# Two hybrid transformer blocks with attention, pooling, state-space and feed-forward layers

A Trainium2 kernel in raw Bass, and a series of changes to it. Each change is traced through the code, then its result is given.

Most layers start with a `norm`: the tensor engine transposes 128-column tiles of the activations into `ps`, the scalar engine copies them, with the gain where there is one, into `xT_hi`, and the vector engine writes the remainder to `xT_lo`. Weights stream through a ring of three `raw` buffers and are split into `w_hi` and `w_lo`, and `product` sums three matmuls of these halves into `ps`. The 1024-wide results gather in `dn`, which is `ps` banks 4 to 7, and the vector engine adds those of the layers in `XU` to the residual `X`, through `post` or `add_to_x`, with an increment of `x_ready` per token half. Ordering between engines is by hand-written semaphores: `xt_ps`, `xt_hi` and `xt_lo` count transposed tiles, `resid` and `unit_used` count weight units, and `kts` turns a norm's name and tile into a running count.

## The inputs

The reference program's inputs, by name, type and shape:

~~~text
x: float32 [1, 256, 1024]
positions: int32 [1, 256]
ffn1_pre: float32 [1, 1024]
ffn1_w_gu: float32 [1, 1024, 5632]
ffn1_w_down: float32 [1, 2816, 1024]
ffn1_post: float32 [1, 1024]
mix_pre: float32 [1, 1024]
w_in: float32 [1, 1024, 1280]
w_pool: float32 [1, 4, 128, 128]
pool_scale: float32 [1, 512]
sinks: float32 [1, 8]
g_pool: float32 [1, 512]
g_attn: float32 [1, 512]
w_out: float32 [1, 1024, 1024]
mix_post: float32 [1, 1024]
ffn2_pre: float32 [1, 1024]
ffn2_w_gu: float32 [1, 1024, 5632]
ffn2_w_down: float32 [1, 2816, 1024]
ffn2_post: float32 [1, 1024]
mem_2: float32 [1, 256, 1024]
positions_2: int32 [1, 256]
norm_mix_w_2: float32 [1, 1024]
w_in_2: float32 [1, 1024, 3760]
ssd_conv_w_2: float32 [1, 4, 2048]
ssd_conv_b_2: float32 [1, 2048]
ssd_dt_bias_2: float32 [1, 16]
ssd_a_log_2: float32 [1, 16]
ssd_d_2: float32 [1, 16]
ssd_norm_w_2: float32 [1, 1024]
mla_q_norm_w_2: float32 [1, 384]
mla_w_q_up_2: float32 [1, 384, 1536]
mla_kv_norm_w_2: float32 [1, 256]
mla_w_kv_up_2: float32 [1, 256, 2048]
w_out_2: float32 [1, 2048, 1024]
norm_memx_w_2: float32 [1, 1024]
norm_mem_w_2: float32 [1, 1024]
w_mem_q_2: float32 [1, 1024, 1024]
w_mem_k_2: float32 [1, 1024, 1024]
w_mem_v_2: float32 [1, 1024, 1024]
w_mem_o_2: float32 [1, 1024, 1024]
norm_ffn_w_2: float32 [1, 1024]
w_ffn_up_2: float32 [1, 1024, 5632]
ffn_conv_w_2: float32 [1, 3, 5632]
ffn_conv_b_2: float32 [1, 5632]
w_ffn_down_2: float32 [1, 2816, 1024]
norm_final_w_2: float32 [1024]
~~~

## The kernel

This version passes the check below. Parts that the changes do not touch are left out, as marked.

~~~python
from contextlib import ExitStack
import numpy as np
import concourse.bass as bass
from concourse import mybir
F32 = mybir.dt.float32
F32R = mybir.dt.float32r
BF16 = mybir.dt.bfloat16
I32 = mybir.dt.int32
ACT = mybir.ActivationFunctionType
ALU = mybir.AluOpType
AX = mybir.AxisListType
P = 128
TT = 2
S = TT * P
D = 1024
KT = D // P
DFF = 2816
EPS = 1e-6
NEG = -1e30
POOL_WINDOWS = (2, 4, 8, 16)
PW = 512
HEADS, HD = 8, 64
THETA1, ROT1 = 500000.0, 16
SH, SP_, SG, SN = 16, 64, 4, 128
THETA2, ROT2 = 10000.0, 32
MH, NOPE, ROPE, MV = 16, 64, 32, 64
QK = NOPE + ROPE
QR, KVR = 384, 256
IN2 = 3760
XBC0, TAIL0 = 1024, 3072
TAILW = IN2 - TAIL0
T_DT, T_Q, T_KV, T_KR = 0, 16, 16 + QR, 16 + QR + KVR
MEMH, MEMD = 4, 256
FC = 256
NCH = DFF // FC
RING = 3
UW = 2048
LAYERS = [("f0", 3 * NCH), ("win", 5), ("wout", 4), ("f1", 3 * NCH), ("in2", 15), ("out_ssd", 4),
# ... lines 39 to 44 left out
UNITS = _n
NORMS = [("f0", (1024,)), ("win", (1024,)), ("wout", (512, 512)), ("f1", (1024,)), ("in2", (1024,)),
         ("out_ssd", (256,) * 4), ("mla", (QR, KVR)), ("out_mla", None), ("mk", (1024,)),
         ("mq", (1024,)), ("mo", None), ("f2", (1024,))]
NIDX = {n: i for i, (n, _) in enumerate(NORMS)}
SCALE_FIRST = ("wout", "out_ssd", "mk", "mq")
GROUPS = [("swa", g, (1, 2), 4, HD) for g in range(2)] + [("mla", g, (1, 2), 4, MV) for g in range(4)] \
# ... lines 52 to 60 left out
ROW_TILES = [_at[0], _at[1], 128, 48]
COL_AT = [0, ROW_TILES[0], ROW_TILES[0] + ROW_TILES[1], ROW_TILES[0] + ROW_TILES[1] + 128]
NCOLS = COL_AT[3] + 48
COL_F0 = NCOLS
FCONV = COL_AT[2]
GAIN = {"f0": "ffn1_pre", "win": "mix_pre", "wout": "g_pool", "f1": "ffn2_pre", "in2": "norm_mix_w_2",
        "out_ssd": "ssd_norm_w_2", "mla": "mla_q_norm_w_2", "mk": "norm_mem_w_2", "mq": "norm_memx_w_2",
        "f2": "norm_ffn_w_2"}
def col(name):
    if name == "ffn1_pre":
        return COL_F0
    t, r, _ = ROWS[name]
    return COL_AT[t] + r
C_ID, C_TRI, C_GT, C_BAND, C_MASK, C_FREQ = 0, 128, 256, 384, 384 + 4 * 384, 384 + 4 * 384 + 256
NFREQ = ROT1 // 2 + ROT2 // 2
C_N = C_FREQ + NFREQ
# ... lines 77 to 100 left out
def two_blocks(nc, a, consts, mla_rows, out):
    with ExitStack() as ctx:
        def sb(name, shape, dt=F32):
            return ctx.enter_context(nc.sbuf_tensor(name, shape, dt))
        def sem(name):
            return ctx.enter_context(nc.semaphore(name))
# ... lines 107 to 109 left out
        X = sb("X", [P, TT, D])
# ... lines 111 to 130 left out
        NA = TT * NFREQ
# ... lines 132 to 191 left out
        PROB = {"swa": (9728, 12800, 1536), "mla": (0, 3072, 1536), "mem": (12288, 14336, 1024)}
        def prob(gi):
            at, _, n = PROB[GROUPS[gi][0]]
            return view(at + gi % 2 * n, n)
        def prob_T(gi):
            _, at, n = PROB[GROUPS[gi][0]]
            return view(at + gi % 2 * n, n)
        ps = ctx.enter_context(nc.psum_tensor("ps", [P, 8, 512], F32))
        dn = ps[:, 4:8, :].rearrange("p (t h) n -> p t (h n)", t=TT)
        def banks(b, n):
            return ps[:, b:b + n, :].rearrange("p b n -> p (b n)")
# ... lines 203 to 206 left out
        def bc(ap, n):
            return ap.unsqueeze(ap.ndim).broadcast_to(list(ap.shape) + [n])
        def bh(ap, n):
            return ap.unsqueeze(1).broadcast_to([ap.shape[0], n] + list(ap.shape[1:]))
# ... lines 211 to 241 left out
        (m_act, m_dve, m3_ps, m3_act, m3_dve) = map(sem, ("m_act", "m_dve", "m3_ps", "m3_act", "m3_dve"))
        (act_step, dve_step, pool_step) = map(sem, ("act_step", "dve_step", "pool_step"))
        def kt_of(name):
            parts = dict(NORMS)[name]
            return -(-sum(parts) // P) if parts else KT
        def kts(name, k=0):
            i = NIDX[name]
            return sum(kt_of(n) for n, _ in NORMS[:i]) + k
        REAL = [n for n, p in NORMS if p]
        def parts_done(name):
            return sum(TT * len(dict(NORMS)[n]) for n in REAL[:REAL.index(name) + 1])
        END = {name: U0[name] + n for name, n in LAYERS}
        XU = ["f0", "wout", "f1", "out_ssd", "out_mla", "mo", "f2"]
        POST = ["f0", "wout", "f1", "final"]
        POST_SCALE = {"f0": 2.0, "wout": 1.0, "f1": 2.0, "final": 1.0}
        XS_OF = {"f0": 0, "win": 1, "f1": 2, "in2": 3, "mq": 5, "f2": 6}
        def width(u):
            if u == U0["in2"] + 10:
                return 8 * (IN2 - 3584)
            if U0["qup"] <= u < U0["kvup"]:
                return 3 * 512
            return UW
        mem_parts = {"f0": [X], "win": [X], "f1": [X], "in2": [X], "mq": [X], "f2": [X], "mk": [mem_x],
                     "wout": [pool_y, o1], "out_ssd": [y_ssd[:, :, g * 256:(g + 1) * 256] for g in range(4)],
                     "mla": [tail[:, :, T_Q:T_Q + QR], tail[:, :, T_KV:T_KV + KVR]]}
        IN2_CHUNKS = [2, 3, 4, 5, 6, 7, 0, 1]
        def in2_unit0(n):
            return U0["in2"] + (2 * n if n <= 5 else 2 * n - 1)
        block = ctx.enter_context(nc.Block())
        @block.sync
        def _(sp):
            def load(k, dst_src, c=0):
                if not isinstance(c, int) or k + 3 * c >= RING:
                    sp.wait_ge(resid, 3 * c + (k - RING + 1))
                for dst, src in dst_src:
                    sp.dma_start(dst, src).then_inc(weights_in[k % RING], 16)
            def rows_by_cols(k, w, row_tile, nk, c0, n):
                src = w.rearrange("(k p) n -> p k n", p=P)
                dst = raw[k % RING][:, 0:nk * n].rearrange("p (k n) -> p k n", k=nk)
                h = (nk + 1) // 2
                return [(dst[:, 0:h], src[:, row_tile:row_tile + h, c0:c0 + n]),
                        (dst[:, h:nk], src[:, row_tile + h:row_tile + nk, c0:c0 + n])]
            def gate_up(k, w, half, c):
                src = w.rearrange("(k p) (g n) -> p k g n", p=P, g=2)
                dst = raw[k % RING][:, :].rearrange("p (k g n) -> p k g n", k=4, g=2)
                return [(dst[:, :, g], src[:, 4 * half:4 * half + 4, g, bass.ds(c * FC, FC)]) for g in range(2)]
            def down(k, w, c):
                src = w.rearrange("(c k p) n -> c k p n", k=2, p=P)
                dst = raw[k % RING][:, :].rearrange("p (k n) -> p k n", k=2)
                rows_ = w.rearrange("(c p) n -> p c n", p=P)
                return [(dst[:, j], rows_[:, bass.ds(2 * c + j, 1), :].rearrange("p c n -> p (c n)")) for j in range(2)]
            def feed_forward(name, gu, dw):
                u = U0[name]
                load(u, gate_up(u, gu, 0, 0))
                load(u + 1, gate_up(u + 1, gu, 1, 0))
                load(u + 2, gate_up(u + 2, gu, 0, 1))
                load(u + 3, gate_up(u + 3, gu, 1, 1))
                load(u + 4, down(u + 4, dw, 0))
                with sp.Fori(0, NCH - 2) as j:
                    load(u + 5, gate_up(u + 5, gu, 0, j + 2), j)
                    load(u + 6, gate_up(u + 6, gu, 1, j + 2), j)
                    load(u + 7, down(u + 7, dw, j + 1), j)
                k = u + 3 * NCH - 1
                load(k, down(k, dw, NCH - 1))
            def two_row_tiles(name, w, first=0):
                for i in range(4):
                    k = U0[name] + i
                    load(k, rows_by_cols(k, w, first + 2 * i, 2, 0, D))
# ... lines 310 to 340 left out
            for t in range(TT):
                sp.wait_ge(x_ready, 2 * len(XU) + t + 1)
                sp.dma_start(out[0].rearrange("(t p) n -> p t n", p=P)[:, t, :], xs[:, t, :]).then_inc(out_written, 16)
            sp.wait_ge(out_written, 16 * TT)
        @block.scalar
        def _(act):
            steps_n = [0]
            def link(ins):
                steps_n[0] += 1
                ins.then_inc(act_step, 1)
                act.wait_ge(act_step, steps_n[0])
            act.dma_start(cst[:, 0:P], consts[:, 0:P]).then_inc(ident_in, 16)
            act.dma_start(rows_f0[:, :], a["ffn1_pre"][0].rearrange("(r n) -> r n", n=P)).then_inc(ident_in, 16)
            def split(k, c=0):
                if isinstance(c, int) and k + 3 * c >= UNITS:
# ... lines 356 to 358 left out
                if not isinstance(c, int) or k + 3 * c >= RING:
                    act.wait_ge(unit_used, 3 * c + (k - RING + 1))
                act.activation(w_hi[k % RING][:, 0:n], raw[k % RING][:, 0:n], ACT.Copy).then_inc(rounded, 1)
            def norm(name):
                parts = dict(NORMS)[name]
                if parts:
                    if name in XS_OF and XS_OF[name]:
                        act.wait_ge(x_ready, 2 * XS_OF[name])
                    elif name == "f0":
                        for t in range(TT):
                            act.wait_ge(x_in[t], 16)
                    for i, src in enumerate(mem_parts[name]):
                        n, at = parts[i], sum(parts[:i])
                        for t in range(TT):
                            act.activation(xs[:, t, at:at + n], src[:, t, :], ACT.Square, scale=float(n) ** -0.5,
                                           accum_out=ssq[:, t, i:i + 1]).then_inc(ssq_done, 1)
                for k in range(kt_of(name)):
                    act.wait_ge(xt_ps, kts(name, min(k // 2 * 2 + 2, kt_of(name))))
                    src = ps[:, k // 2, k % 2 * S:k % 2 * S + S]
                    if parts:
                        g = col(GAIN[name]) + k
                        act.activation(xT_hi[:, k, :], src, ACT.Copy, scale=cols[:, g:g + 1]).then_inc(xt_hi, 1)
                    else:
                        act.activation(xT_hi[:, k, :], src, ACT.Copy).then_inc(xt_hi, 1)
            def post(name):
                i = POST.index(name)
                src = X if name == "final" else dn
                for t in range(TT):
                    if name == "final":
                        act.wait_ge(x_ready, 2 * len(XU) - 1 + t)
                    elif t == 0:
                        act.wait_ge(unit_used, END[name])
# ... lines 391 to 396 left out
            def rstd_is(name):
                act.wait_ge(rstd_done, REAL.index(name) + 1)
            def chunk(f, conv, k, c, peeled):
                j = c if peeled is None else 0
                fc = f * NCH + (peeled if peeled is not None else 2)
                split(k + 2, j)
                split(k + 3, j)
                for t in range(TT):
                    if t == 0:
                        act.wait_ge(gu_ps, j + (fc + 1))
                    else:
                        act.wait_ge(unit_used, 3 * j + (k + 2))
                    if conv:
                        act.activation(act_in[:, t, :], ps[:, t, :], ACT.Copy, scale=rstd[:, t, 0:1]).then_inc(u_ready, 1)
                    else:
                        act.activation(silu_g[:, t, :], ps[:, t, 0:FC], ACT.Silu, scale=rstd[:, t, 0:1]).then_inc(silu_done, 1)
                if peeled != 0:
                    split(k + 4, j)
                if conv:
                    n = fc - 2 * NCH
                    act.wait_ge(uT_ps, j + (n + 1))
                    act.wait_ge(taps_ready, j + (n + 1))
                    for q in range(4):
                        act.activation(conv_y[:, q, :], ps[:, 2 + q // 2, q % 2 * S:q % 2 * S + S], ACT.Identity,
                                       bias=conv_now[:, 6 + q // 2, q % 2:q % 2 + 1],
                                       scale=conv_now[:, 4 + q // 2, q % 2:q % 2 + 1]).then_inc(tap2, 1)
                    act.wait_ge(tap0, 4 * j + (4 * n + 4))
                    act.activation(silu_g[:, :, :], conv_y[:, 0:2, :], ACT.Silu).then_inc(conv_silu, 1)
                    act.wait_ge(conv_s, j + (n + 1))
                    act.activation(hT_hi[:, :, :], act_s[:, :, :], ACT.Copy).then_inc(hT_hi_done, 1)
                else:
                    act.wait_ge(hT_ps, j + (fc + 1))
                    act.activation(hT_hi[:, :, :].rearrange("p a b -> p (a b)"), ps[:, 2, :],
                                   ACT.Copy).then_inc(hT_hi_done, 1)
            def feed_forward(f, conv):
                name = f"f{f}"
                u = U0[name]
                if f == 0:
                    act.wait_ge(cols_ps, 1)
                    act.activation(cols[:, COL_F0:COL_F0 + KT], ps[:, 7, 0:KT], ACT.Copy).then_inc(cols_ready, 1)
                    act.wait_ge(cols_ready, 1)
                norm(name)
                if f == 0:
                    split(0)
                    split(1)
                rstd_is(name)
                chunk(f, conv, u, 0, 0)
                chunk(f, conv, u + 2, 0, 1)
                if f == 0:
                    act.wait_ge(cols_ps, 2)
                    act.activation(cols[:, 0:NCOLS], ps[:, 3, 0:NCOLS], ACT.Copy).then_inc(cols_ready, 1)
                    act.wait_ge(ang_ready, 1)
                    act.activation(trig[:, :, :, :], ang[:, :, :, :], ACT.Sin).then_inc(trig_ready, 1)
                    act.wait_ge(cols_ready, 2)
                with act.Fori(0, NCH - 3) as j:
                    chunk(f, conv, u + 5, j, None)
                chunk(f, conv, u + 3 * NCH - 4, 0, NCH - 1)
                split(u + 3 * NCH + 1)
            def dense(name, units):
                for i in range(units):
                    split(U0[name] + i + 2)
            def exps(gi):
# ... lines 459 to 464 left out
                for t in range(TT):
# ... lines 466 to 476 left out
                    else:
                        last.then_inc(p_ready, 1)
            def attention(first, n):
                exps(first)
                for gi in range(first + 1, first + n):
                    exps(gi)
# ... lines 483 to 486 left out
            for n in range(3):
                for i in range(2 if n < 2 else 1):
                    split(U0["win"] + 2 * n + i + 2)
                act.wait_ge(unit_used, min(U0["win"] + 2 * n + 2, END["win"]))
                w = 512 if n < 2 else 256
                act.activation(z1[:, 0, 512 * n:512 * n + w], ps[:, 2 * n, 0:w], ACT.Copy,
                               scale=rstd[:, 0, 0:1]).then_inc(z1_act, 1)
            act.wait_ge(dT_ps, 1)
            act.activation(dT[:, :, :].rearrange("p a b -> p (a b)"), banks(6, 2), ACT.Copy).then_inc(dT_ready, 1)
            act.wait_ge(qT1_ps, 1)
            act.activation(qT1[:, :, :].rearrange("p a b -> p (a b)"), banks(2, 2), ACT.Copy).then_inc(qT1_ready, 1)
            attention(0, 2)
            act.wait_ge(o_ready, 2)
# ... lines 500 to 507 left out
            for n, c in enumerate(IN2_CHUNKS):
                for i in range(1 if c == 7 else 2):
                    split(in2_unit0(n) + i + 2)
                act.wait_ge(unit_used, in2_unit0(n) + (1 if c == 7 else 2))
                b = n % 2 * 2
                if n < 4:
# ... lines 514 to 544 left out
            for t in range(TT):
                act.activation(xs_tok[:, t, :], dn[:, t, :], ACT.Copy).then_inc(xs_tok_ready, 1)
            act.wait_ge(cum_ps, 1)
            act.activation(sm[:, 8, :], ps[:, 3, 384:416], ACT.Exp).then_inc(cum_exp, 1)
# ... lines 549 to 560 left out
            for i in range(3):
                split(U0["qup"] + i + 2)
                act.wait_ge(unit_used, U0["qup"] + i + 1)
                act.activation(q_tok[:, 0, :, :].rearrange("p a b -> p (a b)")[:, 512 * i:512 * i + 512],
                               ps[:, 2 * i, :], ACT.Copy, scale=rstd[:, 0, 0:1]).then_inc(q2_act, 1)
            for s in range(4):
                if s % 2 == 0:
# ... lines 568 to 574 left out
                act.activation(v_tok[:, 0, 256 * s:256 * s + 256].rearrange("p (h n) -> p h n", h=4), kv[:, :, NOPE:],
                               ACT.Copy, scale=rstd[:, 0, 1:2]).then_inc(kv_act, 1)
            for j in range(0, 16, 2):
                act.wait_ge(mT_ps, j + 1)
                dst = qT2 if j < 8 else kT2
                act.activation(dst[0:QK, 2 * (j % 8):2 * (j % 8) + 2, :], ps[0:QK, j % 8, :].rearrange("p (a b) -> p a b", a=2),
                               ACT.Copy).then_inc(mT_act, 1)
            attention(2, 4)
            norm("out_mla")
# ... lines 584 to 587 left out
            act.wait_ge(unit_used, END["mk"])
            act.activation(m_tok[:, 0, :], dn[:, 0, :], ACT.Copy).then_inc(m_act, 1)
            act.wait_ge(m3_ps, 1)
            act.activation(kT3[:, 0:4, :].rearrange("p a b -> p (a b)"), banks(0, 2), ACT.Copy).then_inc(m3_act, 1)
            dense("mv", 4)
            act.wait_ge(unit_used, END["mv"])
            act.activation(v3[:, 0, :], dn[:, 0, :], ACT.Copy).then_inc(m_act, 1)
            norm("mq")
            dense("mq", 4)
            act.wait_ge(unit_used, END["mq"])
            act.activation(m_tok[:, 0, :], dn[:, 0, :], ACT.Copy).then_inc(m_act, 1)
            act.wait_ge(m3_ps, 2)
            act.activation(qT3[:, 0:4, :].rearrange("p a b -> p (a b)"), banks(0, 2), ACT.Copy).then_inc(m3_act, 1)
            attention(6, 2)
            norm("mo")
# ... lines 603 to 606 left out
        def _(pool):
            steps_n = [0]
            def link(ins):
                steps_n[0] += 1
                ins.then_inc(pool_step, 1)
                pool.wait_ge(pool_step, steps_n[0])
            def load_gain(i):
                name = ["ffn1_post", "mix_post", "ffn2_post", "norm_final_w_2"][i]
                src = a[name] if name == "norm_final_w_2" else a[name][0]
                pool.dma_start(gain_row[:, :], src.partition_broadcast(P)).then_inc(gain_in, 16)
            def norm(name):
                n = len(dict(NORMS)[name])
                pool.wait_ge(ssq_done, parts_done(name))
                link(nc.gpsimd.tensor_scalar(rstd[:, :, 0:n], ssq[:, :, 0:n], EPS, None, ALU.add))
                nc.gpsimd.tensor_tensor(rstd[:, :, 0:n], rstd[:, :, 0:n],
                                        neg_half[:, 0:TT * n].rearrange("p (t n) -> p t n", t=TT),
                                        ALU.pow).then_inc(rstd_done, 1)
            def post(name):
# ... lines 625 to 629 left out
                if i < 3:
                    pool.wait_ge(x_ready, 2 * XU.index(name) + 2)
                    load_gain(i + 1)
            nc.gpsimd.memset(neg_half[:, :], -0.5).then_inc(half_ready, 1)
# ... lines 634 to 663 left out
            def step_rows(i):
                if i >= 4:
                    pool.wait_ge(dm_ps, i - 3)
                t, g = i // SG, i % SG
                nc.gpsimd.tensor_tensor(steps[:, 4 * g:4 * g + 4, :], bh(tri, 4), bc(adt[:, t, 4 * g:4 * g + 4], P),
                                        ALU.mult).then_inc(steps_ready, 1)
# ... lines 670 to 688 left out
            pool.dma_start(kT2[QK:QK + 2, :, :].rearrange("p a b -> p (a b)"), mla_rows[1]).then_inc(mask_rows_in, 16)
            pool.wait_ge(x_ready, 2 * XU.index("out_mla") + 2)
            for t in range(TT):
                pool.dma_start(mem_x[:, t, :], a["mem_2"][0].rearrange("(t p) n -> p t n", p=P)[:, t, :]).then_inc(mem_in, 16)
# ... lines 693 to 696 left out
            def taps(c, n):
                nc.gpsimd.tensor_copy(conv_now[:, :, :], fcols[:, :, bass.ds(n, 2)]).then_inc(taps_ready, 1)
# ... lines 699 to 704 left out
        def _(dve):
            steps_n = [0]
            def link(ins):
                steps_n[0] += 1
                ins.then_inc(dve_step, 1)
                dve.wait_ge(dve_step, steps_n[0])
            TTn = nc.vector.tensor_tensor
            STT = nc.vector.scalar_tensor_tensor
            def scale_rows(dst, src, factor):
                return nc.vector.tensor_scalar(dst, src, factor, None, ALU.mult)
# ... lines 715 to 721 left out
            def rstd_is(name):
                dve.wait_ge(rstd_done, REAL.index(name) + 1)
            def norm(name):
                parts = dict(NORMS)[name]
                if name in SCALE_FIRST:
                    rstd_is(name)
                    at = 0
                    for i, src in enumerate(mem_parts[name]):
                        for t in range(TT):
                            last = nc.vector.tensor_scalar(xs[:, t, at:at + parts[i]], src[:, t, :], rstd[:, t, i:i + 1],
                                                           None, ALU.mult)
                        at += parts[i]
                    last.then_inc(scaled, 1)
                for k in range(kt_of(name)):
                    dve.wait_ge(xt_hi, kts(name, min(k // 2 * 2 + 2, kt_of(name))))
                    src = ps[:, k // 2, k % 2 * S:k % 2 * S + S]
                    hi = xT_hi[:, k, :].bitcast(F32)
                    if parts:
                        g = col(GAIN[name]) + k
                        STT(out=xT_lo[:, k, :], in0=src, scalar=cols[:, g:g + 1], in1=hi, op0=ALU.mult,
                            op1=ALU.subtract).then_inc(xt_lo, 1)
                    else:
                        TTn(xT_lo[:, k, :], src, hi, ALU.subtract).then_inc(xt_lo, 1)
            def post(name):
                i = POST.index(name)
                dve.wait_ge(gain_in, 16 * (i + 1))
                dve.wait_ge(unit_used, END[name])
                for t in (1, 0):
# ... lines 750 to 754 left out
                for t in range(TT):
                    STT(out=X[:, t, :], in0=xs[:, t, :], scalar=post_rstd[:, t:t + 1], in1=X[:, t, :], op0=ALU.mult,
                        op1=ALU.add).then_inc(x_ready, 1)
            def add_to_x(name):
                dve.wait_ge(unit_used, END[name])
                for t in range(TT):
                    TTn(X[:, t, :], dn[:, t, :], X[:, t, :], ALU.add).then_inc(x_ready, 1)
            def chunk(f, conv, k, c, peeled):
                j = c if peeled is None else 0
                fc = f * NCH + (peeled if peeled is not None else 2)
                split(k + 2, j)
                split(k + 3, j)
                if not conv:
                    for t in range(TT):
                        dve.wait_ge(silu_done, 2 * j + (2 * fc + t + 1))
                        STT(out=act_s[:, t, :], in0=ps[:, t, FC:2 * FC], scalar=rstd[:, t, 0:1], in1=silu_g[:, t, :],
                            op0=ALU.mult, op1=ALU.mult).then_inc(s_ready, 1)
                if peeled != 0:
                    split(k + 4, j)
                if conv:
                    n = fc - 2 * NCH
                    for tap, first_done in ((1, tap2), (0, tap1)):
                        back = 2 - tap
                        for q in range(4):
                            dve.wait_ge(first_done, 4 * j + (4 * n + (q // 2 * 2 + 1 if tap == 1 else q) + 1))
                            src = ps[:, 2 + q // 2, q % 2 * S:q % 2 * S + S]
                            STT(out=conv_y[:, q, back:S], in0=src[:, 0:S - back],
                                scalar=conv_now[:, 2 * tap + q // 2, q % 2:q % 2 + 1], in1=conv_y[:, q, back:S],
                                op0=ALU.mult, op1=ALU.add).then_inc(tap1 if tap == 1 else tap0, 1)
                    dve.wait_ge(conv_silu, j + (n + 1))
                    TTn(act_s[:, :, :], silu_g[:, :, :], conv_y[:, 2:4, :], ALU.mult).then_inc(conv_s, 1)
                    dve.wait_ge(hT_hi_done, j + (fc + 1))
                    TTn(hT_lo[:, :, :], act_s[:, :, :], hT_hi[:, :, :].bitcast(F32), ALU.subtract).then_inc(hT_lo_done, 1)
                else:
                    dve.wait_ge(hT_hi_done, j + (fc + 1))
                    TTn(hT_lo[:, :, :].rearrange("p a b -> p (a b)"), ps[:, 2, :],
                        hT_hi[:, :, :].rearrange("p a b -> p (a b)").bitcast(F32), ALU.subtract).then_inc(hT_lo_done, 1)
            n1 = ROT1 // 2
            def angles():
# ... lines 794 to 804 left out
                NA = TT * NFREQ
# ... lines 806 to 822 left out
            def feed_forward(f, conv):
                name = f"f{f}"
                u = U0[name]
                if f == 0:
                    dve.wait_ge(cols_ready, 1)
                norm(name)
                if f == 0:
                    split(0)
                    split(1)
                rstd_is(name)
                chunk(f, conv, u, 0, 0)
                if f == 0:
                    angles()
                chunk(f, conv, u + 2, 0, 1)
                if f == 0:
                    dve.wait_ge(cols_ready, 2)
                with dve.Fori(0, NCH - 3) as j:
                    chunk(f, conv, u + 5, j, None)
                chunk(f, conv, u + 3 * NCH - 4, 0, NCH - 1)
                split(u + 3 * NCH + 1)
            def dense(name, units):
                for i in range(units):
                    split(U0[name] + i + 2)
# ... lines 846 to 870 left out
            def attn_out(gi):
# ... lines 872 to 884 left out
                last.then_inc(o_ready, 1)
            def attention(first, n):
                row_max(first)
                for gi in range(first, first + n):
                    if gi + 1 < first + n:
                        row_max(gi + 1)
                    prob_T_out(gi)
                    attn_out(gi)
            def rope(dst, src, half, sin, cos, tmp):
                (d1, d2), (s1, s2) = dst, src
                TTn(tmp[0], s1, cos, ALU.mult)
# ... lines 896 to 904 left out
            for n in range(3):
                for i in range(2 if n < 2 else 1):
                    split(U0["win"] + 2 * n + i + 2)
                dve.wait_ge(unit_used, min(U0["win"] + 2 * n + 2, END["win"]))
                w = 512 if n < 2 else 256
                scale_rows(z1[:, 1, 512 * n:512 * n + w], ps[:, 2 * n + 1, 0:w], rstd[:, 1, 0:1]).then_inc(z1_dve, 1)
# ... lines 911 to 940 left out
            for n, c in enumerate(IN2_CHUNKS):
# ... lines 942 to 944 left out
                if n <= 5:
                    dve.wait_ge(unit_used, in2_unit0(n) + (1 if c == 7 else 2))
                if n < 4:
                    if n >= 2:
# ... lines 949 to 1081 left out
            for t in range(TT):
                STT(out=xs[:, t, :], in0=X[:, t, :], scalar=post_rstd[:, t:t + 1], in1=gain_row[:, :],
                    op0=ALU.mult, op1=ALU.mult).then_inc(x_ready, 1)
        @block.tensor
        def _(pe):
            def product(out_, lhs, rhs, first, last):
                (lh, ll), (rh, rl) = lhs, rhs
                pe.matmul(out_, lh, rh, start=first, stop=False)
                pe.matmul(out_, lh, rl, start=False, stop=False)
                return pe.matmul(out_, ll, rh, start=False, stop=last)
            def xT(k, t):
                return xT_hi[:, k, t * P:t * P + P], xT_lo[:, k, t * P:t * P + P]
            def wt(k, at, n):
                return w_hi[k % RING][:, at:at + n], w_lo[k % RING][:, at:at + n]
            def norm(name):
                if name in SCALE_FIRST:
                    pe.wait_ge(scaled, SCALE_FIRST.index(name) + 1)
                src = {"out_mla": o2, "mo": o3, "mla": tail[:, :, T_Q:T_Q + QR + KVR]}.get(name, xs if name in SCALE_FIRST else X)
                for t in range(TT):
                    if name in XS_OF and src is X:
                        if XS_OF[name]:
                            pe.wait_ge(x_ready, 2 * XS_OF[name] - 1 + t)
                        else:
                            pe.wait_ge(x_in[t], 16)
                    for k in range(kt_of(name)):
                        ins = pe.transpose(ps[:, k // 2, k % 2 * S + t * P:k % 2 * S + t * P + P],
                                           src[:, t, k * P:k * P + P], ident)
                        if t == 1:
                            ins.then_inc(xt_ps, 1)
                pe.wait_ge(xt_lo, kts(name, kt_of(name)))
            def by_rows(name, i):
                k = U0[name] + i
                pe.wait_ge(resid, k + 1)
                for r in range(2):
                    for t in range(TT):
                        for h in range(2):
                            last = product(dn[:, t, 512 * h:512 * h + 512], xT(2 * i + r, t),
                                           wt(k, 1024 * r + 512 * h, 512), i == 0 and r == 0, i == 3 and r == 1)
                last.then_inc(unit_used, 1)
            def to_1024(name):
                for i in range(4):
                    by_rows(name, i)
            def chunk(k, b, n=512):
                for half in range(2):
                    pe.wait_ge(resid, k + half + 1)
                    for t in range(TT):
                        for r in range(4):
                            last = product(ps[:, b + t, 0:n], xT(4 * half + r, t), wt(k + half, n * r, n),
                                           half == 0 and r == 0, half == 1 and r == 3)
                    last.then_inc(unit_used, 1)
            def narrow(k, b, nk, at, n, stride, end=True):
                pe.wait_ge(resid, k + 1)
                for t in range(TT):
                    for r in range(nk):
                        last = product(ps[:, (b + t) % 8, 0:n], xT(r, t), wt(k, stride * r + at, n), r == 0, r == nk - 1)
                return last
            def gate_up(k, j):
                for half in range(2):
                    pe.wait_ge(resid, 3 * j + (k + half + 1))
                    for t in range(TT):
                        for r in range(4):
                            last = product(ps[:, t, :], xT(4 * half + r, t), wt(k + half, 512 * r, 512),
                                           half == 0 and r == 0, half == 1 and r == 3)
                        if half == 1 and t == 0:
                            last.then_inc(gu_ps, 1)
                    last.then_inc(unit_used, 1)
            def down(k, j, n_hT, first, final):
                pe.wait_ge(hT_lo_done, j + n_hT)
                pe.wait_ge(resid, 3 * j + (k + 1))
                for r in range(2):
                    for t in range(TT):
                        for h in range(2):
                            last = product(dn[:, t, 512 * h:512 * h + 512],
                                           (hT_hi[:, r, t * P:t * P + P], hT_lo[:, r, t * P:t * P + P]),
                                           wt(k, 1024 * r + 512 * h, 512), first and r == 0, final and r == 1)
                last.then_inc(unit_used, 1)
            def turn(f, conv, j, c):
                if conv:
                    for t in range(TT):
                        pe.wait_ge(u_ready, 2 * j + (2 * c + t + 1))
                        for q in range(4):
                            last = pe.transpose(ps[:, 2 + q // 2, q % 2 * S + t * P:q % 2 * S + t * P + P],
                                                act_in[:, t, q * P:q * P + P], ident)
                    last.then_inc(uT_ps, 1)
                else:
                    for t in range(TT):
                        pe.wait_ge(s_ready, 2 * j + (2 * (f * NCH + c) + t + 1))
                        for q in range(2):
                            last = pe.transpose(ps[:, 2, q * S + t * P:q * S + t * P + P],
                                                act_s[:, t, q * P:q * P + P], ident)
                    last.then_inc(hT_ps, 1)
            def small_columns():
                pe.wait_ge(rows_in, 16 * (len(ROWS) + 3))
                for i, n in enumerate(ROW_TILES):
                    last = pe.transpose(ps[:, 3, COL_AT[i]:COL_AT[i] + n], rows[0:n, i, :], ident_n(n))
                last.then_inc(cols_ps, 1)
            def feed_forward(f, conv):
                name = f"f{f}"
                u = U0[name]
                norm(name)
                gate_up(u, 0)
                turn(f, conv, 0, 0)
                gate_up(u + 2, 0)
                down(u + 4, 0, f * NCH + 1, True, False)
                turn(f, conv, 0, 1)
                if f == 0:
                    small_columns()
                with pe.Fori(0, NCH - 3) as j:
                    gate_up(u + 5, j)
                    down(u + 7, j, f * NCH + 2, False, False)
                    turn(f, conv, j, 2)
                gate_up(u + 3 * NCH - 4, 0)
                down(u + 3 * NCH - 2, 0, f * NCH + NCH - 1, False, False)
                turn(f, conv, 0, NCH - 1)
                down(u + 3 * NCH - 1, 0, f * NCH + NCH, False, True)
# ... lines 1197 to 1227 left out
            def turn_probs(gi):
                kind, g, nk, hg, dv = GROUPS[gi]
                pe.wait_ge(p_ready, 2 * gi + 2)
                if gi and GROUPS[gi - 1][0] == kind:
                    pe.wait_ge(pT_ready, gi)
                for i in range(sum(nk) * hg):
                    last = pe.transpose(banks(3, 3)[:, i * P:i * P + P], prob(gi)[:, i * P:i * P + P], ident)
                last.then_inc(pT_ps, 1)
            def weighted(gi):
                kind, g, nk, hg, dv = GROUPS[gi]
                pe.wait_ge(pT_ready, gi + 1)
                if gi and GROUPS[gi - 1][0] == kind:
                    pe.wait_ge(o_ready, gi)
                i = 0
                for t in range(TT):
                    for h in range(hg):
                        for kt in range(nk[t]):
                            if kind == "swa":
                                v = z1[:, kt, 1152 + HD * g:1152 + HD * g + HD]
                            elif kind == "mla":
                                v = v_tok[:, kt, (4 * g + h) * MV:(4 * g + h + 1) * MV]
                            else:
                                v = v3[:, kt, (hg * g + h) * MEMD:(hg * g + h + 1) * MEMD]
                            last = pe.matmul(ps[:, 6 + t, h * dv:h * dv + dv], prob_T(gi)[:, i * P:i * P + P], v,
                                             start=(kt == 0), stop=(kt == nk[t] - 1))
                            i += 1
                last.then_inc(o_ps, 1)
            def attention(first, n):
                scores(first)
                for gi in range(first, first + n):
                    if gi + 1 < first + n:
                        scores(gi + 1)
                    turn_probs(gi)
                    weighted(gi)
            pe.wait_ge(ident_in, 32)
            pe.transpose(ps[:, 7, 0:KT], rows_f0[:, :], ident_n(KT)).then_inc(cols_ps, 1)
            feed_forward(0, False)
            norm("win")
            u = U0["win"]
            chunk(u, 0)
            chunk(u + 2, 2)
            pe.wait_ge(x_ready, 2)
            narrow(u + 4, 4, 8, 0, 256, 256).then_inc(unit_used, 1)
            pe.wait_ge(z1_act, 1)
            pe.wait_ge(z1_dve, 1)
            for g in range(4):
                at = C_BAND + 384 * g
                out_ = ps[:, 6 + g // 2, g % 2 * S:g % 2 * S + S]
                pe.matmul(out_, z1[:, 0, g * P:g * P + P], cst[:, at:at + S], start=True, stop=True)
                last = pe.matmul(out_[:, P:S], z1[:, 1, g * P:g * P + P], cst[:, at + S:at + S + P], start=False, stop=True,
                                 skip_group_check=True)
            last.then_inc(dT_ps, 1)
# ... lines 1280 to 1300 left out
            pe.wait_ge(o_ready, 2)
            norm("wout")
            to_1024("wout")
            feed_forward(1, False)
            norm("in2")
            for n, c in enumerate(IN2_CHUNKS):
                if n >= 2:
                    pe.wait_ge(in2_act, n - 1)
                    pe.wait_ge(in2_dve, n - 1)
                if c == 7:
                    narrow(in2_unit0(n), n % 2 * 2, 8, 0, IN2 - 3584, IN2 - 3584).then_inc(unit_used, 1)
                else:
                    chunk(in2_unit0(n), n % 2 * 2)
                m = n - 1
                if 0 <= m < 4:
                    pe.wait_ge(in2_act, m + 1)
                    pe.wait_ge(in2_dve, m + 1)
                    if m < 2:
                        pe.wait_ge(x_ready, 6)
                    else:
                        pe.wait_ge(conv_tap, 12 * (m - 1))
                    for q in range(4):
                        for t in range(TT):
                            last = pe.transpose(ps[:, 4 + m % 2 * 2 + q // 2, q % 2 * S + t * P:q % 2 * S + t * P + P],
                                                xbc_in[m % 2][:, t, q * P:q * P + P], ident)
# ... lines 1326 to 1361 left out
                last.then_inc(y_ps, 1)
                if i == 3:
                    pe.wait_ge(xd_end_ready, 1)
                    pe.wait_ge(cum_exp, 1)
                    for g_ in range(SG):
                        last = pe.matmul(banks(2, 2)[:, g_ * 256:g_ * 256 + 256], cbm[:, g_, 2 * P:3 * P],
                                         xd_end[:, g_ * 256:g_ * 256 + 256], start=True, stop=True)
                    last.then_inc(off_ps, 1)
            norm("out_ssd")
            to_1024("out_ssd")
            norm("mla")
            pe.wait_ge(x_ready, 2 * XU.index("out_ssd") + 2)
            for i in range(3):
                narrow(U0["qup"] + i, 2 * i, 3, 0, 512, 512).then_inc(unit_used, 1)
            for s_ in range(4):
                k = U0["kvup"] + s_ // 2
                pe.wait_ge(resid, k + 1)
                if s_:
                    pe.wait_ge(q2_act, s_)
                    pe.wait_ge(q2_dve, s_)
                for t in range(TT):
                    for r in range(2):
                        last = product(ps[:, (2 * s_ + 6 + t) % 8, :], xT(3 + r, t), wt(k, 1024 * r + 512 * (s_ % 2), 512),
                                       r == 0, r == 1)
                last.then_inc(unit_used if s_ % 2 else kv_ps, 1)
# ... lines 1387 to 1412 left out
            norm("mk")
            pe.wait_ge(x_ready, 2 * XU.index("out_mla") + 2)
            to_1024("mk")
            pe.wait_ge(m_act, 1)
# ... lines 1417 to 1435 left out
_NAMES = ["x", "positions", "ffn1_pre", "ffn1_w_gu", "ffn1_w_down", "ffn1_post", "mix_pre", "w_in", "w_pool",
# ... lines 1437 to 1442 left out
def kernel(**inputs):
# ... lines 1444 to 1447 left out
    for name in _NAMES:
        v = np.ascontiguousarray(inputs[name])
        arrays[f"in_{name}"] = v
        aps[name] = nc.dram_tensor(f"in_{name}", v.shape, mybir.dt.from_np(v.dtype), kind="ExternalInput").ap()
    fixed = []
    for name, v in zip(("shape_constants", "mla_mask_rows"), constants()):
        arrays[name] = v
        fixed.append(nc.dram_tensor(name, v.shape, F32, kind="ExternalInput").ap())
    out = nc.dram_tensor("out", (1, S, D), F32, kind="ExternalOutput").ap()
# ... lines 1457 to 1460 left out
~~~

## The check

Each version is built for the chip and then run in the instruction-level simulator with its race detector on. The run must end, and the outputs must be finite and agree with the reference within bounds. A version can fail by a data race (a PSUM bank conflict among them), a semaphore race, a deadlock, NaN or inf, wrong values, a read of memory that it has not written, or a refusal by the build. The simulator fills memory that was never written with NaN and refuses most reads of bytes that still belong to an earlier tile.

## Change 1, to the kernel above

~~~diff
--- before.py
+++ after.py
@@ -1108,11 +1108,14 @@
                                            src[:, t, k * P:k * P + P], ident)
                         if t == 1:
                             ins.then_inc(xt_ps, 1)
-                pe.wait_ge(xt_lo, kts(name, kt_of(name)))
+            def xT_there(name, k):
+                if name in NIDX:
+                    pe.wait_ge(xt_lo, kts(name, k + 1))
             def by_rows(name, i):
                 k = U0[name] + i
                 pe.wait_ge(resid, k + 1)
                 for r in range(2):
+                    xT_there(name, 2 * i + r)
                     for t in range(TT):
                         for h in range(2):
                             last = product(dn[:, t, 512 * h:512 * h + 512], xT(2 * i + r, t),
~~~

The change removes the `xt_lo` wait at the end of the tensor engine's `norm` and adds `xT_there`, a wait per k-tile, which `by_rows` calls. Two things are to be checked: whether `gate_up`, `chunk` and `narrow` run only after the `xT_hi` and `xT_lo` tiles they read are written and the `ps` banks they overwrite are read, and whether `kts(name, k + 1)` covers each tile `by_rows` reads.

On the tensor engine `norm` puts tiles 0 to 7 into `ps` banks 0 to 3. The scalar engine reads each bank into `xT_hi`, and the vector engine reads it again and increments `xt_lo`. `gate_up`, `chunk` and `narrow` now wait on `resid` alone. In `f0`, `split(0)` and `split(1)` follow `norm(name)` on both engines, so `resid` stands behind the norm there.

For `win`, `chunk(u, 0)` has `u` = 33 and needs `resid` 34, then 35. Units 33 and 34 are split inside `feed_forward(0, False)`, by `split(k + 4, j)` with k = 29 and by `split(u + 3 * NCH + 1)`, ahead of `norm("win")`. The scalar engine's first read of bank 0 waits for `xt_ps` 8 + 2 = 10, yet the products into `ps[:, b + t, 0:n]`, b = t = 0, wait for no reader. That scalar instruction also writes the `xT_hi` tile that those products read, equally unordered.

`by_rows` waits for tile 2i + r by its own count and writes banks 4 to 7, so it holds. Bank 0 is left with an unordered write and read.

Verdict: it fails with a data race.

Result: the version failed with a data race.

~~~text
PsumBankConflict: PSUM bank conflict (core 0): Activation READ(ps) and the earlier PE WRITE(ps) both use PSUM bank 0, partitions 0-31, and nothing orders them: the earlier instruction is PE instruction #875 and engine Activation is only synchronized with PE instructions through #867. Two engines may not access one 2048-byte PSUM bank within the same 32-partition quadrant at the same time, reads included and whether or not their bytes overlap (here partitions 0-127 on PE and 0-127 on Activation): the bank is one single-ported RAM per partition and the hardware does not arbitrate. On trn2 the NEFF runs to completion and NRT reports TRAINIUM_NC_ERROR_TYPE_PSUM_COLLISION (NRT_EXEC_COMPLETED_WITH_ERR, code 1004), a colliding read can return corrupted data and a colliding Activation or DVE write is mostly dropped; measured for every pairing of a PE write, an Activation read or write and a DVE read or write in one block, clean across quadrants and across banks. Order the two with a semaphore wait, or put them on different banks. (neuron-cc's scheduler fences such pairs, in a pass concourse does not run; Tile serializes the accesses to each PSUM bank.)
[cut]
~~~

## Change 2, to the kernel above

~~~diff
--- before.py
+++ after.py
@@ -251,6 +251,7 @@
         def parts_done(name):
             return sum(TT * len(dict(NORMS)[n]) for n in REAL[:REAL.index(name) + 1])
         END = {name: U0[name] + n for name, n in LAYERS}
+        TURN_BANK = {n: 4 if n in ("f0", "win", "f1", "in2", "f2") else 0 for n, _ in NORMS}
         XU = ["f0", "wout", "f1", "out_ssd", "out_mla", "mo", "f2"]
         POST = ["f0", "wout", "f1", "final"]
         POST_SCALE = {"f0": 2.0, "wout": 1.0, "f1": 2.0, "final": 1.0}
@@ -374,7 +375,7 @@
                                            accum_out=ssq[:, t, i:i + 1]).then_inc(ssq_done, 1)
                 for k in range(kt_of(name)):
                     act.wait_ge(xt_ps, kts(name, min(k // 2 * 2 + 2, kt_of(name))))
-                    src = ps[:, k // 2, k % 2 * S:k % 2 * S + S]
+                    src = ps[:, TURN_BANK[name] + k // 2, k % 2 * S:k % 2 * S + S]
                     if parts:
                         g = col(GAIN[name]) + k
                         act.activation(xT_hi[:, k, :], src, ACT.Copy, scale=cols[:, g:g + 1]).then_inc(xt_hi, 1)
@@ -433,7 +434,7 @@
                 u = U0[name]
                 if f == 0:
                     act.wait_ge(cols_ps, 1)
-                    act.activation(cols[:, COL_F0:COL_F0 + KT], ps[:, 7, 0:KT], ACT.Copy).then_inc(cols_ready, 1)
+                    act.activation(cols[:, COL_F0:COL_F0 + KT], ps[:, 3, 0:KT], ACT.Copy).then_inc(cols_ready, 1)
                     act.wait_ge(cols_ready, 1)
                 norm(name)
                 if f == 0:
@@ -734,7 +735,7 @@
                     last.then_inc(scaled, 1)
                 for k in range(kt_of(name)):
                     dve.wait_ge(xt_hi, kts(name, min(k // 2 * 2 + 2, kt_of(name))))
-                    src = ps[:, k // 2, k % 2 * S:k % 2 * S + S]
+                    src = ps[:, TURN_BANK[name] + k // 2, k % 2 * S:k % 2 * S + S]
                     hi = xT_hi[:, k, :].bitcast(F32)
                     if parts:
                         g = col(GAIN[name]) + k
@@ -1104,15 +1105,18 @@
                         else:
                             pe.wait_ge(x_in[t], 16)
                     for k in range(kt_of(name)):
-                        ins = pe.transpose(ps[:, k // 2, k % 2 * S + t * P:k % 2 * S + t * P + P],
+                        ins = pe.transpose(ps[:, TURN_BANK[name] + k // 2, k % 2 * S + t * P:k % 2 * S + t * P + P],
                                            src[:, t, k * P:k * P + P], ident)
                         if t == 1:
                             ins.then_inc(xt_ps, 1)
-                pe.wait_ge(xt_lo, kts(name, kt_of(name)))
+            def xT_there(name, k):
+                if name in NIDX:
+                    pe.wait_ge(xt_lo, kts(name, k + 1))
             def by_rows(name, i):
                 k = U0[name] + i
                 pe.wait_ge(resid, k + 1)
                 for r in range(2):
+                    xT_there(name, 2 * i + r)
                     for t in range(TT):
                         for h in range(2):
                             last = product(dn[:, t, 512 * h:512 * h + 512], xT(2 * i + r, t),
@@ -1121,11 +1125,13 @@
             def to_1024(name):
                 for i in range(4):
                     by_rows(name, i)
-            def chunk(k, b, n=512):
+            def chunk(k, b, n=512, first=None):
                 for half in range(2):
                     pe.wait_ge(resid, k + half + 1)
                     for t in range(TT):
                         for r in range(4):
+                            if t == 0:
+                                xT_there(first, 4 * half + r)
                             last = product(ps[:, b + t, 0:n], xT(4 * half + r, t), wt(k + half, n * r, n),
                                            half == 0 and r == 0, half == 1 and r == 3)
                     last.then_inc(unit_used, 1)
@@ -1135,11 +1141,13 @@
                     for r in range(nk):
                         last = product(ps[:, (b + t) % 8, 0:n], xT(r, t), wt(k, stride * r + at, n), r == 0, r == nk - 1)
                 return last
-            def gate_up(k, j):
+            def gate_up(k, j, first=None):
                 for half in range(2):
                     pe.wait_ge(resid, 3 * j + (k + half + 1))
                     for t in range(TT):
                         for r in range(4):
+                            if t == 0:
+                                xT_there(first, 4 * half + r)
                             last = product(ps[:, t, :], xT(4 * half + r, t), wt(k + half, 512 * r, 512),
                                            half == 0 and r == 0, half == 1 and r == 3)
                         if half == 1 and t == 0:
@@ -1179,7 +1187,7 @@
                 name = f"f{f}"
                 u = U0[name]
                 norm(name)
-                gate_up(u, 0)
+                gate_up(u, 0, name)
                 turn(f, conv, 0, 0)
                 gate_up(u + 2, 0)
                 down(u + 4, 0, f * NCH + 1, True, False)
@@ -1260,11 +1268,11 @@
                     turn_probs(gi)
                     weighted(gi)
             pe.wait_ge(ident_in, 32)
-            pe.transpose(ps[:, 7, 0:KT], rows_f0[:, :], ident_n(KT)).then_inc(cols_ps, 1)
+            pe.transpose(ps[:, 3, 0:KT], rows_f0[:, :], ident_n(KT)).then_inc(cols_ps, 1)
             feed_forward(0, False)
             norm("win")
             u = U0["win"]
-            chunk(u, 0)
+            chunk(u, 0, first="win")
             chunk(u + 2, 2)
             pe.wait_ge(x_ready, 2)
             narrow(u + 4, 4, 8, 0, 256, 256).then_inc(unit_used, 1)
@@ -1310,7 +1318,7 @@
                 if c == 7:
                     narrow(in2_unit0(n), n % 2 * 2, 8, 0, IN2 - 3584, IN2 - 3584).then_inc(unit_used, 1)
                 else:
-                    chunk(in2_unit0(n), n % 2 * 2)
+                    chunk(in2_unit0(n), n % 2 * 2, first=None if n else "in2")
                 m = n - 1
                 if 0 <= m < 4:
                     pe.wait_ge(in2_act, m + 1)
@@ -1371,6 +1379,7 @@
             to_1024("out_ssd")
             norm("mla")
             pe.wait_ge(x_ready, 2 * XU.index("out_ssd") + 2)
+            xT_there("mla", 4)
             for i in range(3):
                 narrow(U0["qup"] + i, 2 * i, 3, 0, 512, 512).then_inc(unit_used, 1)
             for s_ in range(4):
~~~

The change moves the transposes of five norms to `ps` banks 4 to 7 and the first `cols` transpose to bank 3, and replaces `norm`'s closing `xt_lo` wait with `xT_there` waits at the products. Two things are to be checked: whether `add_to_x("mo")` has finished reading `dn` before `norm("f2")` writes those banks, and whether every product's `xT_hi` and `xT_lo` tiles are covered by an `xt_lo` wait.

`dn` is `ps[:, 4:8, :]` with t outermost, so `dn[:, 0, :]` is banks 4 and 5 and `dn[:, 1, :]` is banks 6 and 7. "mo" is the sixth name in `XU`: its t = 0 add raises `x_ready` to 11, and its t = 1 add, which reads banks 6 and 7, raises it to 12.

`norm("f2")` waits for `2 * XS_OF[name] - 1 + t`, which is 11 at t = 0. All eight transposes of that half then go to bank 4 + k // 2. Tiles 0 to 3 land in banks 4 and 5, already read. Tile 4 lands in bank 6 while the vector engine may still be in the t = 1 add; the wait for 12 comes only after tile 7. The Trainium skill's PSUM page forbids two engines in one bank and quadrant at once, reads included.

The `xt_lo` side holds: `gate_up` and `chunk` with `first` wait for tiles 0 to 7 at t = 0, `by_rows` waits per tile, and `xT_there("mla", 4)` counts all five. Bank 6 is the race.

Verdict: it fails with a data race.

Result: the version failed with a data race.

~~~text
PsumBankConflict: PSUM bank conflict (core 0): PE WRITE(ps) and the earlier DVE READ(ps) both use PSUM bank 6, partitions 0-31, and nothing orders them: the earlier instruction is DVE instruction #558 and engine PE is only synchronized with DVE instructions through #557. Two engines may not access one 2048-byte PSUM bank within the same 32-partition quadrant at the same time, reads included and whether or not their bytes overlap (here partitions 0-127 on DVE and 0-127 on PE): the bank is one single-ported RAM per partition and the hardware does not arbitrate. On trn2 the NEFF runs to completion and NRT reports TRAINIUM_NC_ERROR_TYPE_PSUM_COLLISION (NRT_EXEC_COMPLETED_WITH_ERR, code 1004), a colliding read can return corrupted data and a colliding Activation or DVE write is mostly dropped; measured for every pairing of a PE write, an Activation read or write and a DVE read or write in one block, clean across quadrants and across banks. Order the two with a semaphore wait, or put them on different banks. (neuron-cc's scheduler fences such pairs, in a pass concourse does not run; Tile serializes the accesses to each PSUM bank.)
[cut]
~~~

## Change 3, to the kernel above

~~~diff
--- before.py
+++ after.py
@@ -251,6 +251,7 @@
         def parts_done(name):
             return sum(TT * len(dict(NORMS)[n]) for n in REAL[:REAL.index(name) + 1])
         END = {name: U0[name] + n for name, n in LAYERS}
+        TURN_BANK = {n: 4 if n in ("f0", "win", "f1", "in2", "f2") else 0 for n, _ in NORMS}
         XU = ["f0", "wout", "f1", "out_ssd", "out_mla", "mo", "f2"]
         POST = ["f0", "wout", "f1", "final"]
         POST_SCALE = {"f0": 2.0, "wout": 1.0, "f1": 2.0, "final": 1.0}
@@ -374,7 +375,7 @@
                                            accum_out=ssq[:, t, i:i + 1]).then_inc(ssq_done, 1)
                 for k in range(kt_of(name)):
                     act.wait_ge(xt_ps, kts(name, min(k // 2 * 2 + 2, kt_of(name))))
-                    src = ps[:, k // 2, k % 2 * S:k % 2 * S + S]
+                    src = ps[:, TURN_BANK[name] + k // 2, k % 2 * S:k % 2 * S + S]
                     if parts:
                         g = col(GAIN[name]) + k
                         act.activation(xT_hi[:, k, :], src, ACT.Copy, scale=cols[:, g:g + 1]).then_inc(xt_hi, 1)
@@ -433,7 +434,7 @@
                 u = U0[name]
                 if f == 0:
                     act.wait_ge(cols_ps, 1)
-                    act.activation(cols[:, COL_F0:COL_F0 + KT], ps[:, 7, 0:KT], ACT.Copy).then_inc(cols_ready, 1)
+                    act.activation(cols[:, COL_F0:COL_F0 + KT], ps[:, 3, 0:KT], ACT.Copy).then_inc(cols_ready, 1)
                     act.wait_ge(cols_ready, 1)
                 norm(name)
                 if f == 0:
@@ -734,7 +735,7 @@
                     last.then_inc(scaled, 1)
                 for k in range(kt_of(name)):
                     dve.wait_ge(xt_hi, kts(name, min(k // 2 * 2 + 2, kt_of(name))))
-                    src = ps[:, k // 2, k % 2 * S:k % 2 * S + S]
+                    src = ps[:, TURN_BANK[name] + k // 2, k % 2 * S:k % 2 * S + S]
                     hi = xT_hi[:, k, :].bitcast(F32)
                     if parts:
                         g = col(GAIN[name]) + k
@@ -1100,19 +1101,22 @@
                 for t in range(TT):
                     if name in XS_OF and src is X:
                         if XS_OF[name]:
-                            pe.wait_ge(x_ready, 2 * XS_OF[name] - 1 + t)
+                            pe.wait_ge(x_ready, 2 * XS_OF[name] - (1 - t if name != "f2" else 0))
                         else:
                             pe.wait_ge(x_in[t], 16)
                     for k in range(kt_of(name)):
-                        ins = pe.transpose(ps[:, k // 2, k % 2 * S + t * P:k % 2 * S + t * P + P],
+                        ins = pe.transpose(ps[:, TURN_BANK[name] + k // 2, k % 2 * S + t * P:k % 2 * S + t * P + P],
                                            src[:, t, k * P:k * P + P], ident)
                         if t == 1:
                             ins.then_inc(xt_ps, 1)
-                pe.wait_ge(xt_lo, kts(name, kt_of(name)))
+            def xT_there(name, k):
+                if name in NIDX:
+                    pe.wait_ge(xt_lo, kts(name, k + 1))
             def by_rows(name, i):
                 k = U0[name] + i
                 pe.wait_ge(resid, k + 1)
                 for r in range(2):
+                    xT_there(name, 2 * i + r)
                     for t in range(TT):
                         for h in range(2):
                             last = product(dn[:, t, 512 * h:512 * h + 512], xT(2 * i + r, t),
@@ -1121,11 +1125,13 @@
             def to_1024(name):
                 for i in range(4):
                     by_rows(name, i)
-            def chunk(k, b, n=512):
+            def chunk(k, b, n=512, first=None):
                 for half in range(2):
                     pe.wait_ge(resid, k + half + 1)
                     for t in range(TT):
                         for r in range(4):
+                            if t == 0:
+                                xT_there(first, 4 * half + r)
                             last = product(ps[:, b + t, 0:n], xT(4 * half + r, t), wt(k + half, n * r, n),
                                            half == 0 and r == 0, half == 1 and r == 3)
                     last.then_inc(unit_used, 1)
@@ -1135,11 +1141,13 @@
                     for r in range(nk):
                         last = product(ps[:, (b + t) % 8, 0:n], xT(r, t), wt(k, stride * r + at, n), r == 0, r == nk - 1)
                 return last
-            def gate_up(k, j):
+            def gate_up(k, j, first=None):
                 for half in range(2):
                     pe.wait_ge(resid, 3 * j + (k + half + 1))
                     for t in range(TT):
                         for r in range(4):
+                            if t == 0:
+                                xT_there(first, 4 * half + r)
                             last = product(ps[:, t, :], xT(4 * half + r, t), wt(k + half, 512 * r, 512),
                                            half == 0 and r == 0, half == 1 and r == 3)
                         if half == 1 and t == 0:
@@ -1179,7 +1187,7 @@
                 name = f"f{f}"
                 u = U0[name]
                 norm(name)
-                gate_up(u, 0)
+                gate_up(u, 0, name)
                 turn(f, conv, 0, 0)
                 gate_up(u + 2, 0)
                 down(u + 4, 0, f * NCH + 1, True, False)
@@ -1260,11 +1268,11 @@
                     turn_probs(gi)
                     weighted(gi)
             pe.wait_ge(ident_in, 32)
-            pe.transpose(ps[:, 7, 0:KT], rows_f0[:, :], ident_n(KT)).then_inc(cols_ps, 1)
+            pe.transpose(ps[:, 3, 0:KT], rows_f0[:, :], ident_n(KT)).then_inc(cols_ps, 1)
             feed_forward(0, False)
             norm("win")
             u = U0["win"]
-            chunk(u, 0)
+            chunk(u, 0, first="win")
             chunk(u + 2, 2)
             pe.wait_ge(x_ready, 2)
             narrow(u + 4, 4, 8, 0, 256, 256).then_inc(unit_used, 1)
@@ -1310,7 +1318,7 @@
                 if c == 7:
                     narrow(in2_unit0(n), n % 2 * 2, 8, 0, IN2 - 3584, IN2 - 3584).then_inc(unit_used, 1)
                 else:
-                    chunk(in2_unit0(n), n % 2 * 2)
+                    chunk(in2_unit0(n), n % 2 * 2, first=None if n else "in2")
                 m = n - 1
                 if 0 <= m < 4:
                     pe.wait_ge(in2_act, m + 1)
@@ -1371,6 +1379,7 @@
             to_1024("out_ssd")
             norm("mla")
             pe.wait_ge(x_ready, 2 * XU.index("out_ssd") + 2)
+            xT_there("mla", 4)
             for i in range(3):
                 narrow(U0["qup"] + i, 2 * i, 3, 0, 512, 512).then_inc(unit_used, 1)
             for s_ in range(4):
~~~

The change moves five norms' transposes to `ps` banks 4 to 7, puts `xT_there` waits at the products, and sets `norm("f2")`'s `x_ready` wait to one value for both halves. Two things are to be checked: whether all reads of `dn` precede the transposes into those banks, and whether the `xt_lo` counts cover every `xT_hi` and `xT_lo` tile read by `gate_up`, `chunk`, `narrow` and `by_rows`.

Before `norm("f0")` the tensor engine issues only the `cols` transpose, now in bank 3, outside banks 4 to 7. `win`, `f1` and `in2` follow `post`, where `x_ready` rises on an `STT` that reads `xs`, `post_rstd` and `X`, after `dn` has gone into `xs` and `post_rstd`. `f2` follows `add_to_x("mo")`, which reads `dn[:, 0, :]`, then `dn[:, 1, :]`, raising `x_ready` to 11 and 12. The new wait is 12 - 0 = 12 for both halves, so banks 4 to 7 are all read before the first transpose. The other names keep 2i - 1 + t.

`gate_up(u, 0, name)` and `chunk` with `first` of "win" or "in2" wait for tile `4 * half + r`, 0 to 7, at t = 0; t = 1 and later calls reuse those tiles. `by_rows` waits for `2 * i + r`; "mv" is not in `NIDX` and reads the tiles of `mk`. `xT_there("mla", 4)` asks for five tiles, all that the `qup` and `kvup` products read. Since `xt_lo` follows both engines' reads, `narrow` and `down` also find banks 4 to 7 free.

Verdict: it passes the check.

Result: the version passed the check.
